# A change to a kernel

A Trainium2 kernel in Tile. Each change is traced through the code before it is run; then its result is given, and at the end why.

## The inputs

From the reference program:

~~~python
D_MODEL = 1024
BATCH = 1
SEQ = 512
DEPTH = 2
N_MIXERS = 2
N_A_LAYERS = (DEPTH + 1) // 2
N_B_LAYERS = DEPTH // 2
DIL_CONFIGS = ((128, 1), (512, 4), (2048, 16))
N_GROUPS = len(DIL_CONFIGS)
A_HEADS = 8
A_HEAD_DIM = 128
A_WIDTH = A_HEADS * A_HEAD_DIM
A_QKV_COLS = 3 * N_GROUPS * A_WIDTH
B_HEADS = 8
Q_LORA = 256
KV_LORA = 128
NOPE_DIM = 128
ROPE_DIM = 64
V_DIM = 128
QK_DIM = NOPE_DIM + ROPE_DIM
B_IN_COLS = Q_LORA + KV_LORA + ROPE_DIM
D_FF = 4 * D_MODEL
ROPE_THETA = 10000.0
EPS = 1e-6
Q_BLOCK = 128
NEG_FILL = -1e30
kernel_name = "hybrid_dilated_mla_encoder"
_drawn_inputs = setup_inputs
def setup_inputs(seed: int = 0) -> dict:
    key = jax.random.key(seed)
    ks = jax.random.split(key, 16)
    def w(k, shape, fan_in):
        return jax.random.normal(k, shape, jnp.float32) * (fan_in ** -0.5)
    def gain(k, shape):
        return 1.0 + 0.05 * jax.random.normal(k, shape, jnp.float32)
    return {
        "x": jax.random.normal(ks[0], (BATCH, SEQ, D_MODEL), jnp.float32),
        "norm_mix": gain(ks[1], (DEPTH, D_MODEL)),
        "norm_ffn": gain(ks[2], (DEPTH, D_MODEL)),
        "a_w_qkv": w(ks[3], (N_A_LAYERS, D_MODEL, A_QKV_COLS), D_MODEL),
        "a_q_gain": gain(ks[4], (N_A_LAYERS, N_GROUPS, A_HEAD_DIM)),
        "a_k_gain": gain(ks[5], (N_A_LAYERS, N_GROUPS, A_HEAD_DIM)),
        "a_w_o": w(ks[6], (N_A_LAYERS, A_WIDTH, D_MODEL), A_WIDTH),
        "b_w_in": w(ks[7], (N_B_LAYERS, D_MODEL, B_IN_COLS), D_MODEL),
        "b_q_a_gain": gain(ks[8], (N_B_LAYERS, Q_LORA)),
        "b_w_qb": w(ks[9], (N_B_LAYERS, Q_LORA, B_HEADS * QK_DIM), Q_LORA),
        "b_kv_a_gain": gain(ks[10], (N_B_LAYERS, KV_LORA)),
        "b_w_kvb": w(ks[11], (N_B_LAYERS, KV_LORA, B_HEADS * (NOPE_DIM + V_DIM)), KV_LORA),
        "b_q_gain": gain(ks[12], (N_B_LAYERS, QK_DIM)),
        "b_k_gain": gain(ks[13], (N_B_LAYERS, QK_DIM)),
        "b_w_o": w(ks[14], (N_B_LAYERS, B_HEADS * V_DIM, D_MODEL), B_HEADS * V_DIM),
        "ffn_w1": w(jax.random.fold_in(ks[15], 0), (DEPTH, D_MODEL, D_FF), D_MODEL),
        "ffn_w2": w(jax.random.fold_in(ks[15], 1), (DEPTH, D_FF, D_MODEL), D_FF),
    }
def setup_inputs(seed=0):
    import zlib
    import numpy as np
    out = dict(_drawn_inputs(seed))
    spreads = {}
    factors = {'norm_mix': 3.711,
     'a_q_gain': 8.0,
     'a_k_gain': 8.0,
     'b_q_a_gain': 8.0,
     'b_kv_a_gain': 4.39,
     'b_q_gain': 8.0,
     'b_k_gain': 8.0}
    for name, (base, spread) in spreads.items():
        noise = np.random.default_rng([zlib.crc32(name.encode()), seed]).standard_normal(out[name].shape)
        drawn = base * np.exp(spread * noise) if base else spread * noise
        out[name] = __import__('jax').numpy.asarray(drawn.astype(out[name].dtype))
    for name, factor in factors.items():
        out[name] = (out[name] * factor).astype(out[name].dtype)
    return out
~~~

## The kernel

This version passes the check below. Parts that the changes do not touch are left out, as marked.

~~~python
import math
from contextlib import ExitStack
import numpy as np
import concourse.bass as bass
import concourse.tile as tile
from concourse import mybir
from concourse._compat import with_exitstack
F32 = mybir.dt.float32
F32R = mybir.dt.float32r
AF = mybir.ActivationFunctionType
ALU = mybir.AluOpType
AX = mybir.AxisListType
PSUM = bass.MemoryType.PSUM
P = 128
S = 512
NT = S // P
D = 1024
KD = D // P
NG = 3
HA = 8
HB = 8
DH = 128
QL, KVL, RD = 256, 128, 64
QKD = DH + RD
# ... lines 25 to 29 left out
SCALE_B = 1.0 / math.sqrt(QKD)
SEG_A = [128, 64, 192, 0]
SEG_B = [448, 256, 384, 320]
# ... lines 33 to 35 left out
C_COSA = C_SINB + NT * 32
C_SINA = C_COSA + NT * 64
# ... lines 38 to 45 left out
C_KEEP = C_COSA
# ... lines 47 to 70 left out
def encoder_kernel(ctx: ExitStack, tc: tile.TileContext, x, norm_mix, norm_ffn, a_w_qkv, a_q_gain, a_k_gain,
# ... lines 72 to 74 left out
    V, A, G, PE = nc.vector, nc.scalar, nc.gpsimd, nc.tensor
    uid = [0]
    def nm(s):
        uid[0] += 1
        return f"{s}_{uid[0]}"
    x_v = x[0].rearrange("(m r) d -> m r d", r=NT)
    out_v = out[0].rearrange("(m r) d -> m r d", r=NT)
    cpool = ctx.enter_context(tc.tile_pool(name="cpool", bufs=1))
    big = ctx.enter_context(tc.tile_pool(name="big", bufs=1))
    wp = ctx.enter_context(tc.tile_pool(name="wp", bufs=4))
    gp = ctx.enter_context(tc.tile_pool(name="gp", bufs=1))
    st = ctx.enter_context(tc.tile_pool(name="st", bufs=6))
    acc_p = ctx.enter_context(tc.tile_pool(name="acc_p", bufs=4, space=PSUM))
# ... lines 88 to 94 stand in the diff
    def transpose(o, i):
        PE.transpose(o, i, ident)
    def rstd_of(ss, n, dim, name):
        v = st.tile([P, 8], F32, tag="rs_v", name=nm("rs_v"))
        G.tensor_scalar(v[:, :n], ss, 1.0 / dim, EPS, op0=ALU.mult, op1=ALU.add)
# ... lines 100 to 118 stand in the diff
        kt0 = 0
        for gi, g in enumerate(groups):
# ... lines 121 to 143 stand in the diff
            return [(ah, hi[:, :n], sl), (ah, lo[:, :n], sl), (al, hi[:, :n], sl)]
        return mm
# ... lines 146 to 154 stand in the diff
        for half in range(2):
            tp = tp_p.tile([P, 512], F32, tag="tp", name=nm("tp"))
            for j in range(4):
                transpose(tp[:, j * P:(j + 1) * P], xn[:, (half * 4 + j) * P:(half * 4 + j + 1) * P])
            hi = hT[:, half * 4:half * 4 + 4, 0, r * P:(r + 1) * P]
            lo = hT[:, half * 4:half * 4 + 4, 1, r * P:(r + 1) * P]
            tv = tp.rearrange("p (k t) -> p k t", k=4)
            A.activation(hi, tv, AF.Copy)
            V.tensor_tensor(lo, tv, hi.bitcast(F32), op=ALU.subtract)
    def gain_table(src, n, name):
        t = gp.tile([P, D], F32, tag="gain", name=nm(name))
        nc.sync.dma_start(t[:, :n], src.partition_broadcast(P))
        return t
    def new_hT():
# ... lines 169 to 182 stand in the diff
            tc.tile_pool(name="adram", bufs=2, space=bass.MemoryType.DRAM) as ad:
        ca = ap_.tile([P, C_ALL - C_KEEP], F32, name="ca")
        nc.sync.dma_start(ca, consts[:, C_KEEP:C_ALL])
        def cc(a, b):
            return ca[:, a - C_KEEP:b - C_KEEP]
        cosA = cc(C_COSA, C_SINA).rearrange("p (r d) -> p r d", r=NT)
        sinA = cc(C_SINA, C_M1).rearrange("p (r d) -> p r d", r=NT)
        m1, m2 = cc(C_M1, C_M2), cc(C_M2, C_M0)
        m0 = cc(C_M0, C_SEL).rearrange("p (i k) -> p i k", i=NT)
        sel, r4, sel2, i4 = cc(C_SEL, C_R4), cc(C_R4, C_SEL2), cc(C_SEL2, C_I4), cc(C_I4, C_ALL)
# ... lines 193 to 210 stand in the diff
                a4 = acc.rearrange("p (c d) -> p c d", c=4)
                a5 = acc.rearrange("p (t h d) -> p t h d", t=2, h=2)
                ss = st.tile([P, 8], F32, tag="qss", name=nm("qss"))
                junk = aw.tile([P, P], F32, tag="junk", name=nm("junk"), bufs=1)
                for c in range(4):
                    A.activation(junk, a4[:, c], AF.Square, accum_out=ss[:, c:c + 1])
                t1 = aw.tile([P, 4, DH], F32, tag="t1", name=nm("t1"))
# ... lines 218 to 228 left out
                G.tensor_tensor(t1, t1, rs.unsqueeze(2).broadcast_to([P, 4, DH]), op=ALU.mult)
                tp = tp_p.tile([P, 512], F32, tag="tp", name=nm("tp"))
                for c in range(4):
                    transpose(tp[:, c * P:(c + 1) * P], t1[:, c])
                tv = tp.rearrange("p (c t) -> p c t", c=4)
                if g == 0:
                    dst = qkT.rearrange("p c (m r) -> p c m r", r=NT)[:, :, :, r]
# ... lines 236 to 243 stand in the diff
                for part in range(2 if g == 0 else 1):
                    sc = sc_p.tile([P, 512], F32, tag="sc", name=nm("sc"))
                    pt = Pt[g][h]
                    if g == 0:
                        for ii in range(2):
                            i = 2 * part + ii
                            q_i = qT[:, i * P:(i + 1) * P]
# ... lines 251 to 272 left out
                    for c in cols:
                        A.activation(pt[:, c], pt[:, c], AF.Exp, bias=nb[:, g, h, c:c + 1], scale=SCALE_A,
                                     accum_out=den[:, g, h, c:c + 1])
        def v_block(b, h, vd):
            vt = aw.tile([P, NT, NG, DH], F32, tag="vt", name=nm("vt"))
            def evac(r, acc):
# ... lines 279 to 287 stand in the diff
                V.tensor_tensor(xsel[:, 8 * s_:8 * s_ + 8], t[:, 0].rearrange("p h i -> p (h i)").unsqueeze(2)
                                .broadcast_to([P, 8, 32]), sel.unsqueeze(1).broadcast_to([P, 8, 32]), op=ALU.mult)
            ps = sc_p.tile([P, 512], F32, tag="sc", name=nm("scm"))
            xs = xsel.rearrange("p (s i) j -> p s (i j)", s=4)
            for s_ in range(4):
                PE.matmul(ps[:, 4 * s_:4 * s_ + 4], lhsT=xs[:, s_], rhs=r4, start=True, stop=True)
            V.tensor_copy(m[:, 0], ps[:, 0:8].rearrange("p (h r) -> p h r", h=2))
            V.tensor_copy(den[:, 0], ps[:, 8:16].rearrange("p (h r) -> p h r", h=2))
            mx = st.tile([P, 2, NT], F32, tag="mx", name=nm("mx"), bufs=2)
# ... lines 297 to 311 left out
            for h in range(2):
                V.tensor_tensor(xs2[:, h].rearrange("p (j r) -> p j r", r=NT),
                                e0[:, h].unsqueeze(1).broadcast_to([P, 32, NT]),
                                sel2.unsqueeze(2).broadcast_to([P, 32, NT]), op=ALU.mult)
            ps2 = sc_p.tile([P, 512], F32, tag="sc", name=nm("scm"))
            for h in range(2):
                PE.matmul(ps2[:, 4 * h:4 * h + 4], lhsT=xs2[:, h], rhs=i4, start=True, stop=True)
            V.tensor_copy(e[:, 0], ps2[:, 0:8])
            ev = e.rearrange("p g (h i) -> p g h i", h=2)
# ... lines 321 to 327 stand in the diff
                tp = tp_p.tile([P, 512], F32, tag="tp", name=nm("tp"))
                for r in range(NT):
                    transpose(tp[:, r * P:(r + 1) * P], Pt[g][h][:, r])
                pT = aw.tile([P, 512], F32, tag="pT", name=nm("pT"), bufs=4)
                V.tensor_copy(pT, tp)
                pts.append(pT)
            for part in range(2):
                tp = tp_p.tile([P, 512], F32, tag="tp", name=nm("tp"))
                for i in range(NT):
                    transpose(tp[:, i * P:(i + 1) * P], Pt[0][h][:, i, part * P:(part + 1) * P])
                pT = aw.tile([P, 512], F32, tag="pT", name=nm("pT"), bufs=4)
                A.activation(pT.rearrange("p (i r j) -> p i r j", i=NT, r=NT),
                             tp.rearrange("p (i j r) -> p i r j", i=NT, r=NT), AF.Copy)
                pts.append(pT)
            o = sc_p.tile([P, 512], F32, tag="sc", name=nm("sco"))
            ov = o.rearrange("p (r m) -> p r m", r=NT)
            for r in range(NT):
                for g in (1, 2):
                    PE.matmul(o[:, r * P:(r + 1) * P], lhsT=vt[:, r, g], rhs=pts[g - 1][:, r * P:(r + 1) * P],
# ... lines 347 to 372 stand in the diff
            def evac(r, acc, c=c):
                sl = resid[:, r, 512 * c:512 * c + 512]
                V.tensor_tensor(sl, sl, acc, op=ALU.add)
                if c == 1:
                    norm_tile(r, resid[:, r], gain, hT_n, pool)
            run_block(w_units(w, 512 * c, 512), [1, 1, 1, 1] if c == 0 else [4], 512, act_stationary(oT_hl, 512), evac)
    def mlp(w1, w2, hT_m, resid, pool, done):
        for half in range(2):
            a2 = pool.tile([P, 16, 2, S], F32R, tag="a2", name=nm("a2"))
# ... lines 382 to 401 stand in the diff
                    V.tensor_tensor(sl, sl, acc, op=ALU.add)
                    if half == 1 and c == 1:
                        done(r)
# ... lines 405 to 419 stand in the diff
        def done0(r):
# ... lines 421 to 435 stand in the diff
            gn = bp.tile([P, 2], F32, name="gn")
            for t, src in enumerate((b_q_gain, b_k_gain)):
                nc.sync.dma_start(gr[:, t], src[0, DH:QKD].partition_broadcast(P))
                nc.sync.dma_start(gn[:, t:t + 1], src[0, 0:DH].unsqueeze(1))
            cgB = bp.tile([P, NT, 2, RD], F32, name="cgB")
            sgB = bp.tile([P, NT, 2, RD], F32, name="sgB")
# ... lines 442 to 447 left out
            cT = bp.tile([P, 3, 2, S], F32R, name="cT")
            krr = bp.tile([P, NT, RD], F32, name="krr")
            ssr = bp.tile([P, NT], F32, name="ssr")
            def evac_lat(r, acc):
                junk = bw.tile([P, QL], F32, tag="junkb", name=nm("junkb"), bufs=1)
# ... lines 453 to 468 left out
                V.tensor_tensor(t2[:, 32:64], acc[:, 384:416], sgB[:, r, 1, 0:32], op=ALU.mult)
                G.tensor_tensor(krr[:, r], krr[:, r], t2, op=ALU.add)
                tp = tp_p.tile([P, 512], F32, tag="tp", name=nm("tp"))
                for j in range(3):
                    transpose(tp[:, j * P:(j + 1) * P], cn[:, j * P:(j + 1) * P])
                tv = tp[:, :384].rearrange("p (k t) -> p k t", k=3)
# ... lines 475 to 578 stand in the diff
        with tc.tile_pool(name="bn", bufs=1, reuse_waits="tile") as bn:
            project(oB, b_w_o[0], resid, norm_ffn[1:2, :].rearrange("o d -> (o d)"), hT, bn, "g_ffn1")
    with tc.tile_pool(name="mlp1", bufs=1, reuse_waits="tile") as mp:
        mlp(ffn_w1[1], ffn_w2[1], hT, resid, mp, lambda r: nc.sync.dma_start(out_v[:, r, :], resid[:, r]))
_INS = ['x', 'norm_mix', 'norm_ffn', 'a_w_qkv', 'a_q_gain', 'a_k_gain', 'a_w_o', 'b_w_in', 'b_q_a_gain', 'b_w_qb',
        'b_kv_a_gain', 'b_w_kvb', 'b_q_gain', 'b_k_gain', 'b_w_o', 'ffn_w1', 'ffn_w2']
_OUTS = [((1, 512, 1024), 'float32')]
def kernel(**inputs):
# ... lines 587 to 593 left out
    for name in _INS:
        a = _np.ascontiguousarray(inputs[name])
        arrays[f"in_{name}_dram"] = a
        args.append(nc.dram_tensor(f"in_{name}_dram", a.shape, _mybir.dt.from_np(a.dtype), kind="ExternalInput").ap())
    c = shape_constants()
    arrays["in_consts_dram"] = c
    args.append(nc.dram_tensor("in_consts_dram", c.shape, _mybir.dt.from_np(c.dtype), kind="ExternalInput").ap())
# ... lines 601 to 607 stand in the diff
    return got[0]
~~~

## The check

Each version is built for the chip and then run in the instruction-level simulator with its race detector on. The run must end, and the outputs must be finite and agree with the reference within bounds. A version can fail by a data race, a semaphore race, a deadlock, NaN or inf, wrong values, a read of memory that it has not written, or a refusal by the build. The simulator fills memory that was never written with NaN and refuses most reads of bytes that still belong to an earlier tile. Tile gives a tile its slot at its first write; tiles of one tag take their slots in the order in which the code first writes them, while other ready work may be reordered; a deadlock over slots is found when the kernel is built.

## Change 1, to the kernel above

~~~diff
--- before.py
+++ after.py
@@ -88,7 +88,6 @@
     tp_p = ctx.enter_context(tc.tile_pool(name="tp_p", bufs=2, space=PSUM))
     sc_p = ctx.enter_context(tc.tile_pool(name="sc_p", bufs=2, space=PSUM))
     ck = cpool.tile([P, C_KEEP], F32, name="ck")
-    nc.sync.dma_start(ck, consts[:, 0:C_KEEP])
     ident = ck[:, C_ID:C_ID + P]
     nhalf = cpool.tile([P, 8], F32, name="nhalf")
     V.memset(nhalf, -0.5)
@@ -100,19 +99,25 @@
         r = st.tile([P, 8], F32, tag=name, name=nm(name))
         G.tensor_tensor(r[:, :n], v[:, :n], nhalf[:, :n], op=ALU.pow)
         return r[:, :n]
-    def load_unit(src, nk, dims, n):
+    early = {}
+    def load_raw(src, nk, dims, n):
         raw = wp.tile([P, 2, 512], F32, tag="raw", name=nm("raw"), bufs=3)
-        hi = wp.tile([P, 2, 512], F32R, tag="whi", name=nm("whi"))
-        lo = wp.tile([P, 2, 512], F32R, tag="wlo", name=nm("wlo"))
         dst = raw[:, :nk, :n]
         if dims:
             dst = dst.rearrange("p k (t c) -> p k t c", t=dims)
-        for k in range(nk):
-            nc.sync.dma_start(dst[:, k], src[:, k])
+            for k in range(nk):
+                nc.sync.dma_start(dst[:, k], src[:, k])
+        else:
+            nc.sync.dma_start(dst, src)
+        return raw
+    def load_unit(src, nk, dims, n, key=None):
+        raw = early.pop(key) if key in early else load_raw(src, nk, dims, n)
+        hi = wp.tile([P, 2, 512], F32R, tag="whi", name=nm("whi"))
+        lo = wp.tile([P, 2, 512], F32R, tag="wlo", name=nm("wlo"))
         A.activation(hi[:, :nk, :n], raw[:, :nk, :n], AF.Copy)
         V.tensor_tensor(lo[:, :nk, :n], raw[:, :nk, :n], hi[:, :nk, :n].bitcast(F32), op=ALU.subtract)
         return hi, lo, nk
-    def run_block(units, groups, n, mm, evac, outs=NT):
+    def run_block(units, groups, n, mm, evac, outs=NT, name=None, halves=1):
         accs = [acc_p.tile([P, 512], F32, tag="acc", name=nm("acc")) for _ in range(outs)]
         total = sum(u[1] for u in units)
         ui = 0
@@ -121,23 +126,24 @@
             loaded = []
             for _ in range(g):
                 src, nk, dims = units[ui]
-                loaded.append(load_unit(src, nk, dims, n))
+                loaded.append(load_unit(src, nk, dims, n, (name, ui)))
                 ui += 1
             nkt = 0
-            for o in range(outs):
-                kt = kt0
-                for hi, lo, nk in loaded:
-                    for j in range(nk):
-                        for p_i, (lt, rt, oc) in enumerate(mm(o, kt, hi[:, j], lo[:, j])):
-                            PE.matmul(accs[o][:, oc], lhsT=lt, rhs=rt, start=(kt == 0 and p_i == 0),
-                                      stop=(kt == total - 1 and p_i % 3 == 2))
-                        kt += 1
-                nkt = kt
-                if gi == len(groups) - 1:
-                    evac(o, accs[o])
+            for hv in range(halves):
+                for o in range(outs):
+                    kt = kt0
+                    for hi, lo, nk in loaded:
+                        for j in range(nk):
+                            for p_i, (lt, rt, oc) in enumerate(mm(o, kt, hi[:, j], lo[:, j], hv)):
+                                PE.matmul(accs[o][:, oc], lhsT=lt, rhs=rt, start=(kt == 0 and p_i == 0 and hv == 0),
+                                          stop=(kt == total - 1 and p_i == 2), skip_group_check=halves > 1)
+                            kt += 1
+                    nkt = kt
+                    if gi == len(groups) - 1 and hv == halves - 1:
+                        evac(o, accs[o])
             kt0 = nkt
     def act_stationary(hT, n):
-        def mm(r, kt, hi, lo):
+        def mm(r, kt, hi, lo, hv):
             ah = hT[:, kt, 0, r * P:(r + 1) * P]
             al = hT[:, kt, 1, r * P:(r + 1) * P]
             sl = slice(0, n)
@@ -146,9 +152,9 @@
     def w_units(w, n0, n):
         v = w.rearrange("(k p) c -> p k c", p=P)
         return [(v[:, k:k + 2, n0:n0 + n], 2, None) for k in range(0, v.shape[1], 2)]
-    def norm_tile(r, src, gain_b, hT, pool):
+    def norm_tile(r, src, gain_b, hT, pool, xn_bufs=2):
         ss = st.tile([P, 8], F32, tag="nss", name=nm("nss"))
-        xn = pool.tile([P, D], F32, tag="xn", name=nm("xn"), bufs=2)
+        xn = pool.tile([P, D], F32, tag="xn", name=nm("xn"), bufs=xn_bufs)
         A.activation(xn, src, AF.Square, accum_out=ss[:, 0:1])
         rs = rstd_of(ss[:, 0:1], 1, D, "nrs")
         V.scalar_tensor_tensor(xn, src, rs, gain_b, op0=ALU.mult, op1=ALU.mult)
@@ -169,14 +175,28 @@
         return big.tile([P, KD, 2, S], F32R, tag="hT", name=nm("hT"))
     hT = new_hT()
     x16 = ctx.enter_context(tc.tile_pool(name="x16", bufs=1))
-    gain_b = gain_table(norm_mix[0:1, :].rearrange("o d -> (o d)"), D, "g_mix0")
-    with tc.tile_pool(name="n0", bufs=1, reuse_waits="tile") as n0:
-        for r in range(NT):
-            xt = n0.tile([P, D], F32, tag="xt", name=nm("xt"), bufs=4)
-            nc.sync.dma_start(xt, x_v[:, r, :])
-            norm_tile(r, xt, gain_b, hT, n0)
     w6 = a_w_qkv[0].rearrange("(k p) (t g h d) -> p k t g (h d)", p=P, t=3, g=NG, h=HA)
     w7 = a_w_qkv[0].rearrange("(k p) (t g h d) -> p k t g h d", p=P, t=3, g=NG, h=HA)
+    def qk_units(b, g):
+        return [(w6[:, k:k + 2, 0:2, g, 256 * b:256 * b + 256], 2, 2) for k in range(0, KD, 2)]
+    with tc.tile_pool(name="n0", bufs=1, reuse_waits="tile") as n0:
+        xts = [n0.tile([P, D], F32, tag="xt", name=nm("xt"), bufs=4) for r in range(NT)]
+        def load_x(r):
+            for hf in range(2):
+                nc.sync.dma_start(xts[r][:, 512 * hf:512 * hf + 512], x_v[:, r, 512 * hf:512 * hf + 512])
+        def load_w0(k):
+            early[("first", k)] = load_raw(*qk_units(0, 0)[k], 512)
+        load_x(0)
+        nc.sync.dma_start(ck, consts[:, 0:C_KEEP])
+        gain_b = gain_table(norm_mix[0:1, :].rearrange("o d -> (o d)"), D, "g_mix0")
+        load_w0(0)
+        load_x(1)
+        load_w0(1)
+        load_x(2)
+        load_x(3)
+        load_w0(2)
+        for r in range(NT):
+            norm_tile(r, xts[r], gain_b, hT, n0)
     oT = x16.tile([P, HA, S], F32, tag="x16", name="oT")
     with tc.tile_pool(name="apool", bufs=1, reuse_waits="tile") as ap_, \
             tc.tile_pool(name="aw", bufs=2, reuse_waits="tile") as aw, \
@@ -193,18 +213,17 @@
         gqk = ap_.tile([P, 2, NG * DH], F32, name="gqk")
         for t, src in enumerate((a_q_gain, a_k_gain)):
             nc.sync.dma_start(gqk[:, t, :], src[0].rearrange("g d -> (g d)").partition_broadcast(P))
-        cosg, sing = [], []
-        for g in range(NG):
+        cosg, sing = {}, {}
+        def tables(g):
             cg = ap_.tile([P, NT, 2, DH], F32, name=f"cosg{g}")
             sg = ap_.tile([P, NT, 2, DH], F32, name=f"sing{g}")
             for t in range(2):
                 for hf in range(2):
                     gb = gqk[:, t, g * DH + hf * 64:g * DH + hf * 64 + 64].unsqueeze(1).broadcast_to([P, NT, 64])
-                    G.tensor_tensor(cg[:, :, t, hf * 64:hf * 64 + 64], cosA, gb, op=ALU.mult)
-                    G.tensor_tensor(sg[:, :, t, hf * 64:hf * 64 + 64], sinA, gb, op=ALU.mult)
-            G.tensor_scalar(sg[:, :, :, 64:128], sg[:, :, :, 64:128], -1.0, None, op0=ALU.mult)
-            cosg.append(cg)
-            sing.append(sg)
+                    V.tensor_tensor(cg[:, :, t, hf * 64:hf * 64 + 64], cosA, gb, op=ALU.mult)
+                    V.scalar_tensor_tensor(sg[:, :, t, hf * 64:hf * 64 + 64], sinA, -1.0 if hf else 1.0, gb,
+                                           op0=ALU.mult, op1=ALU.mult)
+            cosg[g], sing[g] = cg, sg
         def qk_block(b, g, Pt, stats, first):
             qkT = aw.tile([P, 4, S], F32, tag="qkT", name=nm("qkT"))
             def evac(r, acc):
@@ -236,8 +255,8 @@
                 else:
                     dst = qkT[:, :, r * P:(r + 1) * P]
                 A.activation(dst, tv, AF.Copy)
-            units = [(w6[:, k:k + 2, 0:2, g, 256 * b:256 * b + 256], 2, 2) for k in range(0, KD, 2)]
-            run_block(units, [4] if first else [1] * 4, 512, act_stationary(hT, 512), evac)
+            run_block(qk_units(b, g), [4] if first else [1] * 4, 512, act_stationary(hT, 512), evac,
+                      name="first" if first else None)
             m, den, nb = stats
             for h in range(2):
                 qT, kT = qkT[:, h], qkT[:, 2 + h]
@@ -279,9 +298,9 @@
                 A.activation(vt[:, r], acc[:, :384].rearrange("p (g d) -> p g d", g=NG), AF.Copy)
             units = [(w7[:, k:k + 2, 2, :, 2 * b + h, :], 2, NG) for k in range(0, KD, 2)]
             run_block(units, [1] * 4, 384, act_stationary(hT, 384), evac)
-            nc.sync.dma_start(vd.rearrange("(m r) (h d) -> m r h d", r=NT, h=2)[:, :, h, :], vt[:, :, 0, :])
+            nc.sync.dma_start(vd.rearrange("(m r) d -> m r d", r=NT), vt[:, :, 0, :])
             return vt
-        def merge(stats, Pt):
+        def merge(stats, Pt, both):
             m, den, _ = stats
             xsel = aw.tile([P, 16, 32], F32, tag="xsel", name=nm("xsel"), bufs=1)
             for s_, t in enumerate((m, den)):
@@ -321,7 +340,7 @@
             for h in range(2):
                 for g in (1, 2, 0):
                     t = Pt[g][h]
-                    G.tensor_tensor(t, t, ev[:, g, h].unsqueeze(2).broadcast_to(list(t.shape)), op=ALU.mult)
+                    (V if both and h == 0 else G).tensor_tensor(t, t, ev[:, g, h].unsqueeze(2).broadcast_to(list(t.shape)), op=ALU.mult)
         def pv(b, h, Pt, vt, v0n, v0c):
             pts = []
             for g in (1, 2):
@@ -347,26 +366,41 @@
                               start=(r == 0 and g == 1), stop=False, skip_group_check=True)
             for i in range(NT):
                 for part, vv in ((0, v0n), (1, v0c)):
-                    PE.matmul(ov[:, :, 32 * i:32 * i + 32], lhsT=vv[:, i, h], rhs=pts[2 + part][:, i * P:(i + 1) * P],
+                    PE.matmul(ov[:, :, 32 * i:32 * i + 32], lhsT=vv[:, i], rhs=pts[2 + part][:, i * P:(i + 1) * P],
                               start=False, stop=(i == NT - 1 and part == 1), skip_group_check=True)
             V.tensor_copy(oT[:, 2 * b + h], o)
         for b in range(HA // 2):
             Pt = [[ap_.tile([P, NT, 256 if g == 0 else P], F32, tag=f"P{g}{h}", name=nm("P")) for h in range(2)]
                   for g in range(NG)]
             stats = [st.tile([P, NG, 2, NT], F32, tag=f"stat{j}", name=nm("stat"), bufs=2) for j in range(3)]
-            for g in range(NG):
-                qk_block(b, g, Pt, stats, b == 0 and g == 0)
-            vd = ad.tile([S, 2 * DH], F32, tag="vd", name=nm("vd"))
-            vts = [v_block(b, h, vd) for h in range(2)]
-            v0n = ap_.tile([P, NT, 2, DH], F32, tag="v0n", name=nm("v0n"))
-            v0c = ap_.tile([P, NT, 2, DH], F32, tag="v0c", name=nm("v0c"))
-            nc.sync.dma_start(v0n, vd.rearrange("(i p) (h d) -> p i h d", p=P, h=2))
-            for i in range(NT):
-                for s_, off in ((0, SEG_A[i]), (1, SEG_B[i])):
-                    nc.sync.dma_start(v0c[64 * s_:64 * s_ + 64, i], vd[off:off + 64, :].rearrange("p (h d) -> p h d", h=2))
-            merge(stats, Pt)
+            def qk_all():
+                for g in range(NG):
+                    if b == 0:
+                        tables(g)
+                    qk_block(b, g, Pt, stats, b == 0 and g == 0)
+            def v_all(h):
+                vd = ad.tile([S, DH], F32, tag="vd", name=nm("vd"), bufs=2)
+                vt = v_block(b, h, vd)
+                v0n = ap_.tile([P, NT, DH], F32, tag="v0n", name=nm("v0n"), bufs=2)
+                v0c = ap_.tile([P, NT, DH], F32, tag="v0c", name=nm("v0c"), bufs=2)
+                nc.sync.dma_start(v0n, vd.rearrange("(i p) d -> p i d", p=P))
+                for i in range(NT):
+                    for s_, off in ((0, SEG_A[i]), (1, SEG_B[i])):
+                        nc.sync.dma_start(v0c[64 * s_:64 * s_ + 64, i], vd[off:off + 64, :])
+                return vt, v0n, v0c
+            last = b == HA // 2 - 1
+            if last:
+                vs = [v_all(0)]
+                qk_all()
+                merge(stats, Pt, True)
+                vs.append(v_all(1))
+                oA = new_hT()
+            else:
+                qk_all()
+                vs = [v_all(0), v_all(1)]
+                merge(stats, Pt, False)
             for h in range(2):
-                pv(b, h, Pt, vts[h], v0n, v0c)
+                pv(b, h, Pt, *vs[h])
     def project(oT_hl, w, resid, gain_src, hT_n, pool, g_name):
         gain = gain_table(gain_src, D, g_name)
         for c in range(2):
@@ -382,20 +416,19 @@
             for grp in range(4):
                 c0 = (half * 4 + grp) * 512
                 first = half == 0 and grp == 0
-                def mm(o, kt, hi, lo, split=first):
+                def mm(o, kt, hi, lo, hv, n=256 if first else 512):
                     wh, wl = hi[:, o * P:(o + 1) * P], lo[:, o * P:(o + 1) * P]
-                    sl = slice(0, 512)
-                    hh, hl = hT_m[:, kt, 0, :], hT_m[:, kt, 1, :]
+                    sl = slice(hv * n, hv * n + n)
+                    hh, hl = hT_m[:, kt, 0, sl], hT_m[:, kt, 1, sl]
                     return [(wh, hh, sl), (wh, hl, sl), (wl, hh, sl)]
                 def evac(o, acc, grp=grp):
                     f = grp * 4 + o
-                    rl = pool.tile([P, S], F32, tag="rl", name=nm("rl"), bufs=3)
+                    rl = pool.tile([P, S], F32, tag="rl", name=nm("rl"), bufs=2)
                     A.activation(rl, acc, AF.Relu)
                     A.activation(a2[:, f, 0], rl, AF.Square)
-                    sq = pool.tile([P, S], F32, tag="sq", name=nm("sq"), bufs=2)
-                    V.tensor_tensor(sq, rl, rl, op=ALU.mult)
-                    V.tensor_tensor(a2[:, f, 1], sq, a2[:, f, 0].bitcast(F32), op=ALU.subtract)
-                run_block(w_units(w1, c0, 512), [1] * 4, 512, mm, evac)
+                    V.tensor_tensor(rl, rl, rl, op=ALU.mult)
+                    V.tensor_tensor(a2[:, f, 1], rl, a2[:, f, 0].bitcast(F32), op=ALU.subtract)
+                run_block(w_units(w1, c0, 512), [4] if first else [1] * 4, 512, mm, evac, halves=2 if first else 1)
             for c in range(2):
                 def evac(r, acc, c=c):
                     sl = resid[:, r, 512 * c:512 * c + 512]
@@ -405,15 +438,16 @@
                 run_block(w_units(w2[2048 * half:2048 * half + 2048, :], 512 * c, 512),
                           [1] * 4 + [4] if half == 1 and c == 1 else [1] * 8, 512, act_stationary(a2, 512), evac)
     resid = None
+    h1p = tc.tile_pool(name="h1p", bufs=1, reuse_waits="tile")
+    h1 = h1p.__enter__()
+    hT = h1.tile([P, KD, 2, S], F32R, name="hT_f0")
     with tc.tile_pool(name="mo", bufs=1, reuse_waits="tile") as mo:
-        oA = mo.tile([P, HA, 2, S], F32R, name="oA")
         for h in range(HA):
             A.activation(oA[:, h, 0], oT[:, h], AF.Copy)
             V.tensor_tensor(oA[:, h, 1], oT[:, h], oA[:, h, 0].bitcast(F32), op=ALU.subtract)
         resid = x16.tile([P, NT, D], F32, tag="x16", name="resid")
         for r in range(NT):
             nc.sync.dma_start(resid[:, r], x_v[:, r, :])
-        hT = new_hT()
         project(oA, a_w_o[0], resid, norm_ffn[0:1, :].rearrange("o d -> (o d)"), hT, mo, "g_ffn0")
     with tc.tile_pool(name="mlp0", bufs=1, reuse_waits="tile") as mp:
         state = {}
@@ -421,15 +455,16 @@
             if r == 0:
                 state["g"] = gain_table(norm_mix[1:2, :].rearrange("o d -> (o d)"), D, "g_mix1")
                 state["hT"] = new_hT()
-            norm_tile(r, resid[:, r], state["g"], state["hT"], mp)
+            norm_tile(r, resid[:, r], state["g"], state["hT"], mp, xn_bufs=1)
         mlp(ffn_w1[0], ffn_w2[0], hT, resid, mp, done0)
+    h1p.__exit__(None, None, None)
     hT = state["hT"]
     if True:
         with tc.tile_pool(name="bpool", bufs=1, reuse_waits="tile") as bp, \
                 tc.tile_pool(name="bw", bufs=2, reuse_waits="tile") as bw:
             cosB = ck[:, C_COSB:C_SINB].rearrange("p (r d) -> p r d", r=NT)
             sinB = ck[:, C_SINB:C_COSA].rearrange("p (r d) -> p r d", r=NT)
-            gl = bp.tile([P, QL + KVL], F32, name="gl")
+            gl = gp.tile([P, D], F32, tag="gain", name="gl")
             nc.sync.dma_start(gl[:, 0:QL], b_q_a_gain[0].partition_broadcast(P))
             nc.sync.dma_start(gl[:, QL:QL + KVL], b_kv_a_gain[0].partition_broadcast(P))
             gr = bp.tile([P, 2, RD], F32, name="gr")
@@ -475,104 +510,162 @@
                 hi, lo = cT[:, :, 0, r * P:(r + 1) * P], cT[:, :, 1, r * P:(r + 1) * P]
                 A.activation(hi, tv, AF.Copy)
                 V.tensor_tensor(lo, tv, hi.bitcast(F32), op=ALU.subtract)
-            run_block(w_units(b_w_in[0], 0, 448), [4], 448, act_stationary(hT, 448), evac_lat)
-            oB = new_hT()
-            for b in range(HB // 2):
-                qn = bw.tile([P, 2, 2, S], F32R, tag="qn", name=nm("qn"))
-                kn = bw.tile([P, 2, 2, S], F32R, tag="kn", name=nm("kn"))
-                qr = bw.tile([P, 2, S], F32R, tag="qr", name=nm("qr"))
-                kr = bw.tile([P, 2, 2, S], F32R, tag="kr", name=nm("kr"))
-                vt = bw.tile([P, NT, 2, DH], F32, tag="vb", name=nm("vb"))
-                rq = bw.tile([P, NT, 2], F32, tag="rqs", name=nm("rqs"))
-                def evac_q(r, acc):
-                    a3 = acc[:, :384].rearrange("p (h d) -> p h d", h=2)
-                    junk = bw.tile([P, QL], F32, tag="junkb", name=nm("junkb"), bufs=1)
-                    ss = st.tile([P, 8], F32, tag="qss", name=nm("qss"))
-                    for h in range(2):
-                        A.activation(junk[:, 0:QKD], a3[:, h], AF.Square, accum_out=ss[:, h:h + 1])
-                    rs = rstd_of(ss[:, 0:2], 2, QKD, "qrs")
-                    G.tensor_scalar(rq[:, r], rs, SCALE_B, None, op0=ALU.mult)
-                    qs = bw.tile([P, 2, DH], F32, tag="qs", name=nm("qs"), bufs=1)
-                    A.activation(qs, a3[:, :, 0:DH], AF.Copy)
-                    rt = bw.tile([P, 2, RD], F32, tag="rt", name=nm("rt"), bufs=1)
-                    r2 = bw.tile([P, 2, RD], F32, tag="r2", name=nm("r2"), bufs=1)
-                    V.tensor_tensor(rt, a3[:, :, DH:QKD], cgB[:, r, 0].unsqueeze(1).broadcast_to([P, 2, RD]), op=ALU.mult)
-                    for hf in range(2):
-                        o_ = 32 - 32 * hf
-                        V.tensor_tensor(r2[:, :, hf * 32:hf * 32 + 32], a3[:, :, DH + o_:DH + o_ + 32],
-                                        sgB[:, r, 0, o_:o_ + 32].unsqueeze(1).broadcast_to([P, 2, 32]), op=ALU.mult)
-                    rd = bw.tile([P, 2, 2, RD], F32, tag="rd", name=nm("rd"), bufs=1)
-                    G.tensor_tensor(rd[:, :, 0], rt, r2, op=ALU.add)
-                    G.tensor_copy(rd[:, :, 1], rd[:, :, 0])
+            wq = b_w_qb[0].rearrange("(k p) c -> p k c", p=P)
+            wkv = b_w_kvb[0].rearrange("(k p) c -> p k c", p=P)
+            def new_pair(p):
+                d = {"p": p}
+                d["qn"], d["qr"] = [None] * NT, [None] * NT
+                d["kn"] = bw.tile([P, 2, 2, S], F32R, tag="kn", name=nm("kn"), bufs=2)
+                d["kr"] = bw.tile([P, 2, 2, S], F32R, tag="kr", name=nm("kr"), bufs=2)
+                d["v"] = bw.tile([P, NT, 2, DH], F32, tag="vb", name=nm("vb"), bufs=2)
+                d["rq"] = bw.tile([P, NT, 2], F32, tag="rqs", name=nm("rqs"), bufs=2)
+                d["wq"] = load_unit(wq[:, :, 384 * p:384 * p + 384], 2, None, 384)
+                d["wkv"] = load_unit(wkv[:, :, 512 * p:512 * p + 512], 1, None, 512)
+                return d
+            def proj(d, which, r, k0, n):
+                hi, lo, nk = d[which]
+                acc = acc_p.tile([P, 512], F32, tag="acc", name=nm("acc"))
+                sl = slice(r * P, (r + 1) * P)
+                for j in range(nk):
+                    for i, (c, w) in enumerate(((0, hi), (0, lo), (1, hi))):
+                        PE.matmul(acc[:, :n], lhsT=cT[:, k0 + j, c, sl], rhs=w[:, j, :n], start=(j == 0 and i == 0),
+                                  stop=(j == nk - 1 and i == 2))
+                return acc
+            def q_chunk(d, r):
+                acc = proj(d, "wq", r, 0, 384)
+                a3 = acc[:, :384].rearrange("p (h d) -> p h d", h=2)
+                junk = bw.tile([P, QL], F32, tag="junkb", name=nm("junkb"), bufs=1)
+                ss = st.tile([P, 8], F32, tag="qss", name=nm("qss"))
+                for h in range(2):
+                    A.activation(junk[:, 0:QKD], a3[:, h], AF.Square, accum_out=ss[:, h:h + 1])
+                rs = rstd_of(ss[:, 0:2], 2, QKD, "qrs")
+                G.tensor_scalar(d["rq"][:, r], rs, SCALE_B, None, op0=ALU.mult)
+                qs = bw.tile([P, 2, DH], F32, tag="qs", name=nm("qs"), bufs=2)
+                A.activation(qs, a3[:, :, 0:DH], AF.Copy)
+                rt = bw.tile([P, 2, RD], F32, tag="rt", name=nm("rt"))
+                r2 = bw.tile([P, 2, RD], F32, tag="r2", name=nm("r2"))
+                V.tensor_tensor(rt, a3[:, :, DH:QKD], cgB[:, r, 0].unsqueeze(1).broadcast_to([P, 2, RD]), op=ALU.mult)
+                for hf in range(2):
+                    o_ = 32 - 32 * hf
+                    V.tensor_tensor(r2[:, :, hf * 32:hf * 32 + 32], a3[:, :, DH + o_:DH + o_ + 32],
+                                    sgB[:, r, 0, o_:o_ + 32].unsqueeze(1).broadcast_to([P, 2, 32]), op=ALU.mult)
+                rd = bw.tile([P, 2, 2, RD], F32, tag="rd", name=nm("rd"), bufs=2)
+                G.tensor_tensor(rd[:, :, 0], rt, r2, op=ALU.add)
+                G.tensor_copy(rd[:, :, 1], rd[:, :, 0])
+                def part2():
                     tp = tp_p.tile([P, 512], F32, tag="tp", name=nm("tp"))
                     for h in range(2):
                         transpose(tp[:, h * P:(h + 1) * P], qs[:, h])
                         transpose(tp[:, (2 + h) * P:(3 + h) * P], rd[:, h].rearrange("p c d -> p (c d)"))
                     tv = tp.rearrange("p (c t) -> p c t", c=4)
-                    sl = slice(r * P, (r + 1) * P)
-                    A.activation(qn[:, :, 0, sl], tv[:, 0:2], AF.Copy, scale=gn[:, 0:1])
-                    V.scalar_tensor_tensor(qn[:, :, 1, sl], tv[:, 0:2], gn[:, 0:1], qn[:, :, 0, sl].bitcast(F32),
+                    qn = bw.tile([P, 2, 2, P], F32R, tag=f"qn{r}", name=nm("qn"), bufs=1)
+                    qr = bw.tile([P, 2, P], F32R, tag=f"qr{r}", name=nm("qr"), bufs=1)
+                    d["qn"][r], d["qr"][r] = qn, qr
+                    A.activation(qn[:, :, 0], tv[:, 0:2], AF.Copy, scale=gn[:, 0:1])
+                    V.scalar_tensor_tensor(qn[:, :, 1], tv[:, 0:2], gn[:, 0:1], qn[:, :, 0].bitcast(F32),
                                            op0=ALU.mult, op1=ALU.subtract)
-                    A.activation(qr[:, :, sl], tv[:, 2:4], AF.Copy)
-                    V.tensor_tensor(qr[64:128, :, sl], tv[64:128, 2:4], qr[64:128, :, sl].bitcast(F32), op=ALU.subtract)
-                def evac_kv(r, acc):
-                    a4 = acc.rearrange("p (h c d) -> p h c d", h=2, c=2)
-                    junk = bw.tile([P, QL], F32, tag="junkb", name=nm("junkb"), bufs=1)
-                    ss = st.tile([P, 8], F32, tag="kss", name=nm("kss"))
-                    for h in range(2):
-                        A.activation(junk[:, 0:DH], a4[:, h, 0], AF.Square, accum_out=ss[:, h:h + 1])
-                    G.tensor_tensor(ss[:, 0:2], ss[:, 0:2], ssr[:, r:r + 1].broadcast_to([P, 2]), op=ALU.add)
-                    rs = rstd_of(ss[:, 0:2], 2, QKD, "krs")
-                    A.activation(vt[:, r], a4[:, :, 1], AF.Copy)
-                    ks = bw.tile([P, 2, DH], F32, tag="ks", name=nm("ks"), bufs=1)
-                    V.tensor_tensor(ks, a4[:, :, 0], rs.unsqueeze(2).broadcast_to([P, 2, DH]), op=ALU.mult)
-                    kd = bw.tile([P, 2, 2, RD], F32, tag="kd", name=nm("kd"), bufs=1)
-                    for h in range(2):
-                        G.tensor_scalar(kd[:, h], krr[:, r].unsqueeze(1).broadcast_to([P, 2, RD]), rs[:, h:h + 1], None,
-                                        op0=ALU.mult)
+                    A.activation(qr, tv[:, 2:4], AF.Copy)
+                    V.tensor_tensor(qr[64:128], tv[64:128, 2:4], qr[64:128].bitcast(F32), op=ALU.subtract)
+                return part2
+            def kv_chunk(d, r):
+                acc = proj(d, "wkv", r, 2, 512)
+                a4 = acc.rearrange("p (h c d) -> p h c d", h=2, c=2)
+                junk = bw.tile([P, QL], F32, tag="junkb", name=nm("junkb"), bufs=1)
+                ss = st.tile([P, 8], F32, tag="kss", name=nm("kss"))
+                for h in range(2):
+                    A.activation(junk[:, 0:DH], a4[:, h, 0], AF.Square, accum_out=ss[:, h:h + 1])
+                G.tensor_tensor(ss[:, 0:2], ss[:, 0:2], ssr[:, r:r + 1].broadcast_to([P, 2]), op=ALU.add)
+                rs = rstd_of(ss[:, 0:2], 2, QKD, "krs")
+                A.activation(d["v"][:, r], a4[:, :, 1], AF.Copy)
+                ks = bw.tile([P, 2, DH], F32, tag="ks", name=nm("ks"), bufs=2)
+                V.tensor_tensor(ks, a4[:, :, 0], rs.unsqueeze(2).broadcast_to([P, 2, DH]), op=ALU.mult)
+                kd = bw.tile([P, 2, 2, RD], F32, tag="kd", name=nm("kd"), bufs=2)
+                for h in range(2):
+                    G.tensor_scalar(kd[:, h], krr[:, r].unsqueeze(1).broadcast_to([P, 2, RD]), rs[:, h:h + 1], None,
+                                    op0=ALU.mult)
+                def part2():
                     tp = tp_p.tile([P, 512], F32, tag="tp", name=nm("tp"))
                     for h in range(2):
                         transpose(tp[:, h * P:(h + 1) * P], ks[:, h])
                         transpose(tp[:, (2 + h) * P:(3 + h) * P], kd[:, h].rearrange("p c d -> p (c d)"))
                     tv = tp.rearrange("p (c t) -> p c t", c=4)
                     sl = slice(r * P, (r + 1) * P)
+                    kn, kr = d["kn"], d["kr"]
                     A.activation(kn[:, :, 0, sl], tv[:, 0:2], AF.Copy, scale=gn[:, 1:2])
                     V.scalar_tensor_tensor(kn[:, :, 1, sl], tv[:, 0:2], gn[:, 1:2], kn[:, :, 0, sl].bitcast(F32),
                                            op0=ALU.mult, op1=ALU.subtract)
                     A.activation(kr[:, :, 0, sl], tv[:, 2:4], AF.Copy)
                     V.tensor_tensor(kr[:, :, 1, sl], tv[:, 2:4], kr[:, :, 0, sl].bitcast(F32), op=ALU.subtract)
-                wq = b_w_qb[0].rearrange("(k p) c -> p k c", p=P)
-                wkv = b_w_kvb[0].rearrange("(k p) c -> p k c", p=P)
-                cq, ckv = cT[:, 0:2], cT[:, 2:3]
-                run_block([(wq[:, :, 384 * b:384 * b + 384], 2, None)], [1], 384, act_stationary(cq, 384), evac_q)
-                run_block([(wkv[:, :, 512 * b:512 * b + 512], 1, None)], [1], 512, act_stationary(ckv, 512), evac_kv)
-                for h in range(2):
-                    pT = [bw.tile([P, S], F32, tag=f"pT{j}", name=nm("pT"), bufs=1) for j in range(NT)]
-                    for r in range(NT):
-                        sl = slice(r * P, (r + 1) * P)
-                        sc = sc_p.tile([P, 512], F32, tag="sc", name=nm("sc"))
-                        ops = [(qn[:, h, 0, sl], kn[:, h, 0]), (qn[:, h, 0, sl], kn[:, h, 1]),
-                               (qn[:, h, 1, sl], kn[:, h, 0]), (qr[:, h, sl], kr[:, h, 0]), (qr[:, h, sl], kr[:, h, 1])]
-                        for i, (lt, rt) in enumerate(ops):
-                            PE.matmul(sc, lhsT=lt, rhs=rt, start=(i == 0), stop=(i == 4))
-                        mx = st.tile([P, 4], F32, tag="bmx", name=nm("bmx"))
-                        V.tensor_reduce(mx[:, 0:1], sc, axis=AX.X, op=ALU.max)
-                        V.tensor_scalar(mx[:, 1:2], mx[:, 0:1], rq[:, r, h:h + 1], -1.0, op0=ALU.mult, op1=ALU.mult)
-                        pe = bw.tile([P, S], F32, tag="pe", name=nm("pe"), bufs=3)
-                        A.activation(pe, sc, AF.Exp, bias=mx[:, 1:2], scale=rq[:, r, h:h + 1], accum_out=mx[:, 2:3])
-                        V.reciprocal(mx[:, 3:4], mx[:, 2:3])
-                        G.tensor_scalar(pe, pe, mx[:, 3:4], None, op0=ALU.mult)
-                        tp = tp_p.tile([P, 512], F32, tag="tp", name=nm("tp"))
-                        for j in range(NT):
-                            transpose(tp[:, j * P:(j + 1) * P], pe[:, j * P:(j + 1) * P])
-                        for j in range(NT):
-                            eng = V.tensor_copy if j % 2 else A.copy
-                            eng(pT[j][:, sl], tp[:, j * P:(j + 1) * P])
-                    o = sc_p.tile([P, 512], F32, tag="sc", name=nm("sco"))
+                return part2
+            def score(d, h, r):
+                qn, qr, kn, kr = d["qn"][r], d["qr"][r], d["kn"], d["kr"]
+                rq = d["rq"][:, r, h:h + 1]
+                sc = sc_p.tile([P, 512], F32, tag="sc", name=nm("sc"))
+                ops = [(qn[:, h, 0], kn[:, h, 0]), (qn[:, h, 0], kn[:, h, 1]), (qn[:, h, 1], kn[:, h, 0]),
+                       (qr[:, h], kr[:, h, 0]), (qr[:, h], kr[:, h, 1])]
+                for i, (lt, rt) in enumerate(ops):
+                    PE.matmul(sc, lhsT=lt, rhs=rt, start=(i == 0), stop=(i == 4))
+                mx = st.tile([P, 4], F32, tag="bmx", name=nm("bmx"))
+                V.tensor_reduce(mx[:, 0:1], sc, axis=AX.X, op=ALU.max)
+                V.tensor_scalar(mx[:, 1:2], mx[:, 0:1], rq, -1.0, op0=ALU.mult, op1=ALU.mult)
+                pe = bw.tile([P, S], F32, tag="pe", name=nm("pe"), bufs=3)
+                A.activation(pe, sc, AF.Exp, bias=mx[:, 1:2], scale=rq, accum_out=mx[:, 2:3])
+                V.reciprocal(mx[:, 3:4], mx[:, 2:3])
+                V.tensor_scalar(pe, pe, mx[:, 3:4], None, op0=ALU.mult)
+                def part2(pT):
+                    tp = tp_p.tile([P, 512], F32, tag="tp", name=nm("tp"))
                     for j in range(NT):
-                        PE.matmul(o, lhsT=vt[:, j, h], rhs=pT[j], start=(j == 0), stop=(j == NT - 1))
-                    A.activation(oB[:, 2 * b + h, 0], o, AF.Copy)
-                    V.tensor_tensor(oB[:, 2 * b + h, 1], o, oB[:, 2 * b + h, 0].bitcast(F32), op=ALU.subtract)
+                        transpose(tp[:, j * P:(j + 1) * P], pe[:, j * P:(j + 1) * P])
+                    tv = tp.rearrange("p (j t) -> p j t", j=NT)
+                    dst = pT[:, :, r * P:(r + 1) * P]
+                    if r % 2:
+                        A.activation(dst, tv, AF.Copy)
+                    else:
+                        V.tensor_copy(dst, tv)
+                return part2
+            def pv_b(d, h, pT):
+                o = acc_p.tile([P, 512], F32, tag="acc", name=nm("acco"))
+                for j in range(NT):
+                    PE.matmul(o, lhsT=d["v"][:, j, h], rhs=pT[:, j], start=(j == 0), stop=(j == NT - 1))
+                hh = 2 * d["p"] + h
+                A.activation(oB[:, hh, 0], o, AF.Copy)
+                V.tensor_tensor(oB[:, hh, 1], o, oB[:, hh, 0].bitcast(F32), op=ALU.subtract)
+            run_block(w_units(b_w_in[0], 0, 448), [4], 448, act_stationary(hT, 448), evac_lat)
+            oB = new_hT()
+            cur = new_pair(0)
+            late = []
+            for r in range(NT):
+                late += [kv_chunk(cur, r), q_chunk(cur, r)]
+                if r:
+                    late.pop(0)()
+                    late.pop(0)()
+            for f in late:
+                f()
+            pend, tail, nxt, pT = [], [], None, None
+            plan = {1: [(kv_chunk, 0)], 2: [(kv_chunk, 1)], 3: [(kv_chunk, 2)], 4: [(kv_chunk, 3), (q_chunk, 0)],
+                    5: [(q_chunk, 1)], 6: [(q_chunk, 2)], 7: [(q_chunk, 3)]}
+            for s_ in range(HB * NT + 2):
+                p, c = divmod(s_, 8)
+                if s_ < HB * NT:
+                    if c == 0 and p:
+                        cur = nxt
+                    pend.append((cur, c // 4, c % 4, score(cur, c // 4, c % 4)))
+                if s_ >= 2:
+                    d, h2, r2, f = pend.pop(0)
+                    if r2 == 0:
+                        pT = bw.tile([P, NT, S], F32, tag="pT", name=nm("pT"))
+                    f(pT)
+                    if r2 == 3:
+                        pv_b(d, h2, pT)
+                if p + 1 < HB // 2:
+                    if c == 1:
+                        nxt = new_pair(p + 1)
+                    fresh = [fn(nxt, r) for fn, r in plan.get(c, [])]
+                    if c == 7:
+                        tail, fresh = tail + fresh, []
+                    for f in tail:
+                        f()
+                    tail = fresh
     bh = ctx.enter_context(tc.tile_pool(name="bh", bufs=1, reuse_waits="tile"))
     hT = bh.tile([P, KD, 2, S], F32R, name="hT_f1")
     if True:
@@ -601,7 +694,7 @@
     for i, (shape, dtype) in enumerate(_OUTS):
         dt = _mybir.dt.from_np(_np.dtype(dtype))
         args.append(nc.dram_tensor(f"out_{i}_dram", shape, dt, kind="ExternalOutput").ap())
-    with _tile.TileContext(nc) as tc:
+    with _tile.TileContext(nc, schedule_with_timeline_sim=True) as tc:
         encoder_kernel(tc, *args)
     r = _run(nc, [arrays], core_ids=[0])
     got = tuple(r.results[0][f"out_{i}_dram"] for i in range(len(_OUTS)))
~~~

### Trace

1. Hunks in order.
 - The `ck` load moves from the pool setup to after `load_x(0)`.
 - `load_unit` splits into `load_raw` (tag `raw`, bufs 3) and conversion, with a dictionary `early`. Units without `dims` load in one DMA.
 - `run_block` gains `name` and `halves`, and mm functions gain `hv`.
 - `norm_tile` gains `xn_bufs`.
 - The n0 block loads x by halves and preloads three raw tiles.
 - The tables move to V, one call per group.
 - V storage goes per head: `vd`, `v0n`, `v0c`, with bufs 2 each.
 - The last `b` runs `v_all(0)` first, splits merge between V and G, and takes `oA` from tag `hT`.
 - mlp: `n=256` halves for the first group, `sq` dropped, `rl` bufs 2.
 - `hT_f0` moves to a new pool h1, closed by hand. `gl` goes to tag `gain`.
 - The B layer becomes a pipeline over 34 steps with `qn{r}`, `qr{r}`, `pT`, `pend`, `tail`.
 - `schedule_with_timeline_sim=True`.

2. Is `ck` read before its load? `ident = ck[:, C_ID:C_ID + P]` only makes a view. The printed lines up to the load touch `nhalf` and `xts[0]` only; the first transpose is in `norm_tile`, after `nc.sync.dma_start(ck, ...)`. `gain_b` is also loaded before the first `norm_tile`, and `xts[r]` gets both 512-column halves, so all 1024 columns are written.

3. Can the early raw tiles deadlock? First writes of tag `raw` are units 0, 1, 2 (three slots). Keys are `("first", 0..2)`. `run_block` passes `(name, ui)` before `ui += 1`, so units 0, 1, 2 pop and unit 3 calls `load_raw`. Unit 3 needs slot 0, freed by the A and V conversion of unit 0, which stands before it in code. The whi/wlo tags have 4 bufs for `[4]`. Between them on the sync queue come `ca` and `gqk`, which wait at most for n0 tiles, and those end with `norm_tile`, whose inputs were queued earlier. No other raw load falls between, since at b=0 `qk_all` runs first. No cycle exists.

4. Shapes of `load_raw`. With `dims`, `dst[:, k]` is [P, t, c] as before. Without, `dst` is [P, nk, n] against src [P, 2, n], or [P, 1, 512] for wkv because KVL=128. These agree.

5. Accumulation with `halves=2`: is the second half lost? Groups are `[4]`, total 8. For hv=0, o=0 the first matmul has start and writes columns 0:256. hv=1 has no start and writes 256:512. The Trainium skill's PSUM page says a first_mm clears the written bits of the whole bank and a matmul without it overwrites where the bit is clear, then adds. So kt=0, p_i=0 overwrites, and the later 23 add. All quadrants are covered, as the output has 128 partitions. An hv=1 matmul ahead of hv=0 would break this, but both write one bank of one tile, where Tile keeps two matmuls in the queue order of the code, and PE runs its matmuls in that order. Stop at hv=0 is covered by `skip_group_check=halves > 1`. `evac` runs only at hv=1, when both halves exist. `kt = kt0` resets for each `o` in each half, so both halves pair the weights with the same k tiles of `hT_m`. `p_i == 2` equals the old condition for three-entry lists, and all printed mm functions return three.

6. The mlp evac: `V.tensor_tensor(rl, rl, rl, ...)` overwrites `rl` after A has read it for Square. Tile orders that read before the write. The last line then subtracts `a2[:, f, 0]` from rl squared, the same arithmetic as `sq`.

7. Tables: hf=0 factor 1.0, hf=1 factor -1.0, matching the removed negation of 64:128. Operands start at partition 0 in SBUF, legal for VectorE. `tables(g)` precedes `qk_block(b, g)` at b=0 and the dictionaries keep the entries for later b. The readers in evac lie in left-out lines; indexing by g works for a dictionary.

8. V per head: `vd` [512,128], written whole as [128,4,128] from `vt[:, :, 0, :]`. Reads take 448+64=512 at most. `v0n` and `v0c` are written on all partitions (64*s_ for s_=0,1) for i=0..3, and `lhsT=vv[:, i]` is [128,128]. Two tiles per b, bufs 2; b+1's first write waits for `pv(b, 0)`, earlier in code. `vt` has 2 slots, likewise. At the last b, `v_all(0)` before `qk_all` needs only b=2's slots.

9. `oA` on tag `hT`, bufs 1: the old hT's last read is in `v_all(1)`, before `oA = new_hT()`. Its first write is in mo, after `pv`. The next holder is `state["hT"]`, first written in `done0`, after project has read oA. Then oB, after the `b_w_in` block. Each holder's readers precede the next writer. Every slice of oA, h=0..7 and both halves, is written before project.

10. Space. mo: earlier big 32 KiB and oA 32; now big and h1, equal. mlp0: big 32, h1 32, a2 64, rl 4, xn 4 = 136 KiB. The passing mlp1 held big 32, bh 32, a2 64, rl 6, sq 4 = 138, beside the same outer pools. mlp1 now falls to 132. B pools: qn 16 to 8, qr 8 to 4, pT 8 to 16, plus qs, rd, ks, kd 1 each and rt, r2 0.5 each: 12 removed and 13 added, less gl's 1.5. No growth. h1 is closed after mlp0's pool and before bpool, so the nesting is last-in first-out.

11. `gl` on tag `gain`: it follows g_mix1, whose readers are the done0 norms; g_ffn1 follows after evac_lat. Columns 0:384 are written. The lines that read `gl` are left out, so a whole-tile read cannot be excluded there, but the separate loads of QL and KVL suggest slices.

12. B prologue: r=0 leaves kv0 and q0 pending. r=1 makes kv1 and q1, then runs kv0 and q0. r=2 makes the third ks/kd/qs/rd tiles after the first pair was read. Two slots suffice. r=3 leaves two, run after the loop. All qn, qr, kn, kr and rq exist before step 0.

13. B pipeline, middle pair. c=1: pop index 8p-1, which runs `pv_b` of the previous pair h=1, then `new_pair(p+1)` takes slots of pair p-1, already read. Can qn{r}, bufs 1, overwrite a live tile? q_chunk(0) at c=4 has its part2 in the tail at c=5; the last score on qn0 is at c=4. qn1: part2 at c=6, score c=5. qn2 and qn3: part2 at c=7, after `score(cur, 1, 3)`. All reads come first. At c=7 qs for q2 and q3 are both live: two slots.

14. `pe`, bufs 3, with lag 2: score(s) holds s, s-1, s-2, exactly three, then f(s-2) frees one. `pT` is new at r2=0, written for r2=0..3, read at r2=3 whole. Steps 32 and 33 only pop, so all 32 scores finish. p=3 adds no pair.

15. PSUM: 4+2+2 banks as before. Each chunk's acc is read within its own part 1, so acc order has no cycle. `qr[64:128]` and `tv[64:128, 2:4]` both start at 64. GpSimd ops here touch SBUF only. `proj` uses k0=0 with nk=2 and k0=2 with nk=1, as cq and ckv did.

16. No fault survives. The riskiest access is the single-slot `qn{r}` rewrite, closed by `if c == 7: tail, fresh = tail + fresh, []` after the score, with the unstarted second PSUM half next. Residual risk lies in the left-out `gl` readers and in the new scheduling option. The forecast is a pass.

Verdict before the run: it passes the check (chance of passing: 87 in 100).

### Result

The version passed the check.

## Why change 1 passed

A near version deadlocked:

~~~text
DeadlockException: Deadlock detected!
Tile whi_1796_9693 (needed by I-9695, InstActivation from kernel.py::117) is waiting for a slot of tag 'whi' of pool 'wp' (bufs=4); all of that tag's slots are held by whi_1512_8615, whi_1515_8621, whi_1638_9059, whi_1641_9065.
Tile raw_1804_9781 (needed by I-9782, InstDMACopy from kernel.py::111) is waiting for a slot of tag 'raw' of pool 'wp' (bufs=3); all of that tag's slots are held by raw_1795_9691, raw_1798_9721, raw_1801_9751.
Tile vb_1509_8611 (needed by I-8651, InstActivation from kernel.py::572) is waiting for a slot of tag 'vb' of pool 'bw' (bufs=2); all of that tag's slots are held by vb_1296_7910, vb_1386_8186.
[cut]
~~~

From that version to this one (the hunks that bear on the fault; 7 others are left out):

~~~diff
--- before.py
+++ after.py
@@ -635,20 +642,13 @@
             for f in late:
                 f()
-            pend, tail, nxt = [], [], None
+            pend, tail, nxt, pT = [], [], None, None
+            plan = {1: [(kv_chunk, 0)], 2: [(kv_chunk, 1)], 3: [(kv_chunk, 2)], 4: [(kv_chunk, 3), (q_chunk, 0)],
+                    5: [(q_chunk, 1)], 6: [(q_chunk, 2)], 7: [(q_chunk, 3)]}
             for s_ in range(HB * NT + 2):
-                p, h, r = s_ // 8, s_ // 4 % 2, s_ % 4
+                p, c = divmod(s_, 8)
                 if s_ < HB * NT:
-                    if h == 0 and r == 0 and p:
+                    if c == 0 and p:
                         cur = nxt
-                    if h == 0 and r == 0 and p + 1 < HB // 2:
-                        nxt = new_pair(p + 1)
-                    pend.append((cur, h, r, score(cur, h, r)))
-                    if p + 1 < HB // 2:
-                        tail.append((kv_chunk, q_chunk)[h](nxt, r))
-                if len(tail) > 1 or (tail and r == 3 and h == 1):
-                    tail.pop(0)()
-                    if r == 3 and h == 1:
-                        while tail:
-                            tail.pop(0)()
+                    pend.append((cur, c // 4, c % 4, score(cur, c // 4, c % 4)))
                 if s_ >= 2:
                     d, h2, r2, f = pend.pop(0)
@@ -658,4 +658,13 @@
                     if r2 == 3:
                         pv_b(d, h2, pT)
+                if p + 1 < HB // 2:
+                    if c == 1:
+                        nxt = new_pair(p + 1)
+                    fresh = [fn(nxt, r) for fn, r in plan.get(c, [])]
+                    if c == 7:
+                        tail, fresh = tail + fresh, []
+                    for f in tail:
+                        f()
+                    tail = fresh
     bh = ctx.enter_context(tc.tile_pool(name="bh", bufs=1, reuse_waits="tile"))
     hT = bh.tile([P, KD, 2, S], F32R, name="hT_f1")
~~~

The place most likely to break is the two-slot tag `vb` in the B pipeline. `kv_chunk` first writes a new pair's tile with `A.activation(d["v"][:, r], a4[:, :, 1], AF.Copy)`, and `pv_b` reads the old one two steps after the pair's last score. Here `if c == 1: nxt = new_pair(p + 1)` and the first `kv_chunk` stand below `if r2 == 3: pv_b(d, h2, pT)`. At step 9 pair 0's last `pv_b` is therefore traced before pair 2's first `vb` write.

The near version called `new_pair` at `h == 0 and r == 0` and ran `kv_chunk` in that same trip. Pair 2's write came at step 8, with pairs 0 and 1 holding both slots and pair 0's last read still to come at step 9.

The message fits: `vb_1509_8611` waits while `vb_1296_7910` and `vb_1386_8186` hold the tag. The `whi` and `raw` waits are likely later loads backed up behind it. What held back the `pv_b` is not printed. ScalarE order does not explain it: the holders `whi_1638_9059` and `whi_1641_9065` are first written by ScalarE copies traced after I-8651, so ScalarE work went on past the waiting `vb` copy. Likely it is the order of tag `tp`: at step 9 the near version ran the first kv chunk's `part2` above `pend.pop(0)`, so its `tp` comes before the one for the last row of `pT`, and its transposes need `ks`, which VectorE reads from the same PSUM bank as the waiting `vb` copy and which Tile then orders after that copy. The slot rule comes from the statement of the check, the holders from the message.

On a chip. No chip run of this version is shown, and a pass in the simulator leaves that open.

The trace in hindsight. Step 13 decided it: "which runs `pv_b` of the previous pair h=1, then `new_pair(p+1)` takes slots of pair p-1, already read" is the true reason, given in passing without naming `vb`.

Step 16 is false in "the single-slot `qn{r}` rewrite, closed by `if c == 7: tail, fresh = tail + fresh, []`". That line brings q3's write forward ahead of the next pair's scores. The rewrite is kept safe by `score` for the old pair standing earlier: row 3 is scored at c=7, before the tail runs.

Step 11 rested on left-out lines for the `gl` readers; the pass settles that doubt and the scheduling option.

To carry over. When a software pipeline starts the next stage's tiles early on a two-slot tag, find the lagged last reader of the tile two stages back, and check that it stands in the code before the new tile's first write.
